# A change to a kernel

A Trainium2 kernel in raw Bass. Each change is traced through the code before it is run; then its result is given, and at the end why.

## The inputs

From the reference program:

~~~python
D_MODEL = 1024
BATCH = 1
SEQ = 256
DEPTH = 2
EPS = 1e-6
SB_HEADS = 8
SB_HEAD_DIM = D_MODEL // 16
SB_WIDTH = SB_HEADS * SB_HEAD_DIM
SB_BLOCK = 128
GLA_HEADS = 4
GLA_DV = D_MODEL // 8
GLA_DK = GLA_DV // 2
GLA_KW = GLA_HEADS * GLA_DK
GLA_VW = GLA_HEADS * GLA_DV
GLA_GATE_RANK = 16
GLA_GATE_NORM = 16.0
GLA_CHUNK = 64
AB_SPLITS = [SB_WIDTH, 2 * SB_WIDTH, 3 * SB_WIDTH,
             3 * SB_WIDTH + GLA_KW, 3 * SB_WIDTH + 2 * GLA_KW,
             3 * SB_WIDTH + 2 * GLA_KW + GLA_VW,
             3 * SB_WIDTH + 2 * GLA_KW + 2 * GLA_VW]
AB_IN = 3 * SB_WIDTH + 2 * GLA_KW + 2 * GLA_VW + GLA_GATE_RANK
AB_MIX = SB_WIDTH + GLA_VW
SGU_WIDTH = 2 * D_MODEL
SGU_GROUPS = 8
SGU_GROUP_DIM = SGU_WIDTH // SGU_GROUPS
SGU_CHUNK = 128
PEER_HEADS = 8
PEER_TOPK = 16
N_KEYS = 128
N_EXPERTS = N_KEYS * N_KEYS
PEER_QDIM = 256
PEER_QHALF = PEER_QDIM // 2
PEER_TOKEN_BLOCK = 128
kernel_name = "hybrid_sb_gla_sgu_peer"
_drawn_inputs = setup_inputs
def setup_inputs(seed: int = 0) -> dict:
    key = jax.random.key(seed)
    ks = jax.random.split(key, 20)
    n_even = (DEPTH + 1) // 2
    n_odd = DEPTH // 2
    nrm = jax.random.normal
    f32 = jnp.float32
    return {
        "x": nrm(ks[0], (BATCH, SEQ, D_MODEL), f32),
        "norm_mix": 1.0 + 0.02 * nrm(ks[1], (DEPTH, D_MODEL), f32),
        "norm_ffn": 1.0 + 0.02 * nrm(ks[2], (DEPTH, D_MODEL), f32),
        "ab_w_in": nrm(ks[3], (n_even, D_MODEL, AB_IN), f32) * D_MODEL ** -0.5,
        "ab_w_alpha2": nrm(ks[4], (n_even, GLA_GATE_RANK, GLA_KW), f32) * GLA_GATE_RANK ** -0.5,
        "ab_b_alpha2": 0.1 * nrm(ks[5], (n_even, GLA_KW), f32),
        "ab_gla_norm": 1.0 + 0.02 * nrm(ks[6], (n_even, GLA_VW), f32),
        "ab_w_out": nrm(ks[7], (n_even, AB_MIX, D_MODEL), f32) * AB_MIX ** -0.5,
        "c_w_in": nrm(ks[8], (n_odd, D_MODEL, 2 * SGU_WIDTH), f32) * D_MODEL ** -0.5,
        "c_v_norm": 1.0 + 0.02 * nrm(ks[9], (n_odd, SGU_WIDTH), f32),
        "c_w_spatial": nrm(ks[10], (n_odd, SGU_GROUPS, SGU_CHUNK, SGU_CHUNK), f32) * SGU_CHUNK ** -0.5,
        "c_b_spatial": 1.0 + 0.02 * nrm(ks[11], (n_odd, SGU_GROUPS, SGU_CHUNK), f32),
        "c_w_out": nrm(ks[12], (n_odd, SGU_WIDTH, D_MODEL), f32) * SGU_WIDTH ** -0.5,
        "peer_w_q": nrm(ks[13], (DEPTH, D_MODEL, PEER_HEADS * PEER_QDIM), f32) * D_MODEL ** -0.5,
        "peer_subkeys": nrm(ks[14], (DEPTH, PEER_HEADS, 2, N_KEYS, PEER_QHALF), f32) * PEER_QHALF ** -0.5,
        "peer_u": nrm(ks[15], (DEPTH, N_EXPERTS, D_MODEL), f32) * D_MODEL ** -0.5,
        "peer_v": nrm(ks[16], (DEPTH, N_EXPERTS, D_MODEL), f32) * PEER_HEADS ** -0.5,
        "final_norm": 1.0 + 0.02 * nrm(ks[17], (D_MODEL,), f32),
    }
def setup_inputs(seed=0):
    import zlib
    import numpy as np
    out = dict(_drawn_inputs(seed))
    spreads = {}
    factors = {}
    for name, (base, spread) in spreads.items():
        noise = np.random.default_rng([zlib.crc32(name.encode()), seed]).standard_normal(out[name].shape)
        drawn = base * np.exp(spread * noise) if base else spread * noise
        out[name] = __import__('jax').numpy.asarray(drawn.astype(out[name].dtype))
    for name, factor in factors.items():
        out[name] = (out[name] * factor).astype(out[name].dtype)
    return out
~~~

## The kernel

This version passes the check below. Parts that the changes do not touch are left out, as marked.

~~~python
import concourse.bass as bass
from concourse import mybir
from collections import namedtuple
from contextlib import ExitStack
P = 128
NBLK = 2
T = P * NBLK
D = 1024
KT = D // P
CH = 512
EPS = 1e-6
SBH, SBD = 8, 64
GH, GDK, GDV, GC = 4, 64, 128, 64
RANK = 16
GATE_NORM = 16.0
SGW, SGG, SGC = 2048, 8, 256
PH, TOPK, NK = 8, 16, 128
# ... lines 18 to 20 left out
SLOTS = 8
STEPS = NE
PARTS = 4
PHEADS = PH // PARTS
PQ = 2 * PHEADS
WB = 4
# ... lines 27 to 29 left out
IDENT_MASKS = 2
MIX_COLS, GLA_COLS, ALPHA_COLS, BIAS_COLS = 0, 2 * KT, 2 * KT + GH, 2 * KT + GH + 2
GAIN_COLS = BIAS_COLS + SGG
VNORM_COLS = GAIN_COLS + 3 * KT
N_COLS = VNORM_COLS + SGW // P
# ... lines 35 to 41 stand in the diff
            "VEC": lambda: 2, "VVEC": lambda: 2,
            "QPROD": lambda: 1, "QDOT": lambda: 1,
            "ZPROJ": lambda: 1, "MIXG": lambda: 1, "MIXT": lambda: 1, "MIXO": lambda: 1,
            }.get(kind, lambda: 0)()
TAKES = {"HTAKE": "TRANSPOSE", "STAKE": "SOUT", "GLATAKE": "GLAT", "QTAKE": "QPROD", "DTAKE": "QDOT", "QMORE": "QPROD", "ZMORE": "ZPROJ", "OMORE": "MIXO",
         "ZTAKE": "ZPROJ", "GTAKE": "MIXG", "TTAKE": "MIXT", "OTAKE": "MIXO"}
PIECES_OF = {"QMORE": 4, "ZMORE": 2, "OMORE": 2}
def first_chunk_holds(layer, m):
    return layer == 0 and m == 0
def chunks_of(kind, args):
    if kind == "QPROD":
        layer, b, m, heads = args
# ... lines 54 to 60 stand in the diff
    return [(hd, kb, 1) for hd in (2 * i - 4, 2 * i - 3) for kb in range(NBLK)]
STICK_BANK = (0, 1, 2, 3, 0, 1)
GAINS = ("ffn0", "ffn1", "final")
ALL = tuple(range(PHEADS))
TILES = 2 * PHEADS
# ... lines 66 to 73 left out
def gather_with(layer, b, *schedules):
# ... lines 75 to 77 left out
    out, at = [("ACC", layer, b)], 0
    for step in range(STEPS):
        if step in behind or step + 1 == STEPS:
            out.append(("GATHER", layer, b, at, step + 1))
            out += behind.get(step, [])
# ... lines 83 to 86 left out
def scored(layer, b, m, heads):
    q = (layer, b, m, heads)
    return [("QPROD", *q)] + [("QMORE", *q, i) for i in range(1, 2 * len(heads))] + [("QTAKE", *q), ("QDOT", *q)]
def projected(at, layer, b, m, gap=2):
# ... lines 91 to 98 left out
def ranked(at, layer, b, hd, gap=1):
# ... lines 100 to 108 left out
def trunk_for(b, gap, order, between={}):
    out = [(0, ("QKEYS", 1))] if b == 0 else []
    out += [(1, ("ADD", 0, b))] + normed(2, "mix1", b) + [(5, ("TRANSPOSE", (b,), "mix1")), (6, ("HTAKE", (b,), "mix1"))]
    at = 7
# ... lines 113 to 133 left out
    for n in range(2):
        steps = [int(at + gap * q) for q in range(O_PIECES)]
        out += [(steps[0], ("MIXO", b, n))] + [(steps[q], ("OMORE", b, n, q)) for q in range(1, O_PIECES)]
        at += gap * O_PIECES
        out += [(steps[-1] + 2, ("OTAKE", b, n))]
    at = steps[-1] + 2
    out += normed(at + 1, "ffn1", b) + [(at + 4, ("TRANSPOSE", (b,), "ffn1")), (at + 5, ("HTAKE", (b,), "ffn1"))]
# ... lines 141 to 146 left out
def parts_of_layer0():
    out = [(0, ("SOUT", 1)), (1, ("STAKE", 1)), (1, ("GLASTAT", 1)), (2, ("GLAMEAN", 1)), (3, ("GLAOUT", 1)),
# ... lines 149 to 151 left out
    out += [(15, ("TRANSPOSE", (1,), "ffn0")), (16, ("HTAKE", (1,), "ffn0"))]
    return (out + projected(12, 0, 0, 1, 1) + ranked(20, 0, 0, 2) + ranked(26, 0, 0, 3)
            + projected(27, 0, 0, 2) + ranked(38, 0, 0, 4, 2) + projected(38, 0, 1, 1, 5) + ranked(50, 0, 0, 5, 2)
            + projected(56, 0, 1, 2, 3) + projected(68, 0, 0, 3, 1.5) + ranked(77, 0, 0, 6) + projected(76, 0, 1, 0, 4)
            + ranked(85, 0, 0, 7, 2) + projected(91, 0, 1, 3, 4) + ranked(97, 0, 1, 0, 2) + ranked(108, 0, 1, 1, 2)
            + ranked(120, 0, 1, 2))
def rest_of_layer0():
    return (ranked(2, 0, 1, 3, 2) + ranked(14, 0, 1, 4, 2) + ranked(26, 0, 1, 5, 2) + ranked(37, 0, 1, 6, 2)
# ... lines 160 to 174 stand in the diff
        + gather_with(0, 1, trunk_for(0, 1.9, Z_ORDER[0]), rest_of_layer0())
        + gather_with(1, 0, ranks_for(0), trunk_for(1, 1.6, Z_ORDER[1], {4: (0, 2), 0: (0, 3)}))
        + gather_with(1, 1, [(1, ("ADD", 1, 0))], parts_for(1), normed(14, "final", 0) + [(16, ("STORE", 0))])
        + [("FINISH",)])
IDS_ORDER = {stage[1:]: k for k, stage in enumerate(s for s in PLAN if s[0] == "GEXP")}
Place = namedtuple("Place", "bank chunk x_writes banks")
def walk():
    bank = chunk = x_writes = 0
    banks, chunks = {}, {}
    for kind, *args in PLAN:
        first = (TAKES[kind], *args[:PIECES_OF.get(kind, len(args))]) if kind in TAKES else (kind, *args)
        banks[kind, *args] = banks[first] if kind in TAKES else bank
        if first == (kind, *args):
            shared = kind == "QPROD" and args[0] == 0 and args[1] == 1 and args[2] > 0
            chunks[first] = chunks["QPROD", 0, 0, *args[2:]] if shared else chunk
        yield kind, args, Place(banks[kind, *args], chunks.get(first, chunk), x_writes, banks)
        bank += banks_of(kind, args)
        chunk += chunks_of(kind, args)
        x_writes += kind in ("ADD", "OADD") or (kind == "OTAKE" and args[1] == 1)
def half_uses(kind, args, places):
    if kind == "ZPROJ":
        return (places["ZMORE", *args, 1], places["ZMORE", *args, 3])
    if kind == "MIXO":
        return tuple(places["OMORE", *args, q] for q in (1, 3, 5, 7))
    if kind == "QPROD":
        last = (0, 1, *args[2:]) if args[0] == 0 else args
# ... lines 201 to 203 left out
def weight_rooms():
# ... lines 205 to 217 left out
    for kind, args, at in walk():
        for i in range(chunks_of(kind, args)):
# ... lines 220 to 222 left out
            for half in range(2):
                if uses is None:
                    room, wait = 2 * (n % 2) + half, "used"
                    used_until[room] = places["OUT", 1, i, 3] if kind == "WOUT" else places[name]
                elif name in kept and half in kept_halves[kept[name]]:
                    room, wait = homes[kept[name]][half], None
# ... lines 229 to 270 left out
def trunk(nc, x_in, cols, ab_w_in, ab_w_rank, ab_w_alpha2, ab_w_out, c_w_in, c_spatial, c_w_out,
# ... lines 272 to 277 left out
    with ctx:
        def sb(name, shape, dt=f32):
            return ctx.enter_context(nc.sbuf_tensor(name, shape, dt))
        def sem(name):
            return ctx.enter_context(nc.semaphore(name))
        x = sb("x", [P, NBLK, D])
        h = sb("h", [P, NBLK, D])
        hT = sb("hT", [P, KT, T])
# ... lines 286 to 290 left out
        scores = sb("scores", [P, 2 * PH * NK])
        scores1 = sb("scores1", [P, 2 * PH * NK])
# ... lines 293 to 295 left out
        keysT = sb("keysT", [P, 2 * PH, NK])
        spatialT = sb("spatialT", [P, SGG, P])
        queries = sb("queries", [P, 3, CH])
        diag = sb("diag", [P, SLOTS, P])
# ... lines 300 to 317 left out
        experts = sb("experts", [P, NBLK, NE], i32)
        gates = sb("gates", [P, NBLK, NE])
        dots = sb("dots", [P, SLOTS])
        gelus = sb("gelus", [P, SLOTS])
        acc = [ctx.enter_context(nc.psum_tensor(f"acc{k}", [P, CH], f32)) for k in range(4)]
        work = [ctx.enter_context(nc.psum_tensor(f"work{k}", [P, CH], f32)) for k in range(WB)]
        def slots(k, n=1):
            return ring[:, :, :].rearrange("p a b -> p (a b)")[:, k * D:(k + n) * D]
        wide_rooms = [weights[:, i // 2, i % 2 * 4:i % 2 * 4 + 4, :] for i in range(4)] + [
            tile.rearrange("p (k n) -> p k n", n=CH) for tile in (scores1[:, :], z[:, SGW:2 * SGW], z[:, 0:SGW])] + [
            more[:, i] for i in range(2)]
        more_rows = more[:, :, :, :].rearrange("p a k n -> p (a k n)")
        first_chunk = z[:, :].rearrange("p (k n) -> p k n", n=CH)
        suffix = stick_masks[:, 0:2, :]
        before = stick_masks[:, 2, :]
        beyond = stick_masks[:, 3, :]
        gain_cols = consts[:, MIX_COLS:MIX_COLS + 2 * KT]
        gla_cols = consts[:, GLA_COLS:GLA_COLS + GH]
        b_alpha = consts[:, ALPHA_COLS:ALPHA_COLS + 2]
        b_spatial = consts[:, BIAS_COLS:BIAS_COLS + SGG]
        gain_final = scores1[:, 0:D]
        prob0 = slots(0).rearrange("p (j t) -> p j t", t=P)
# ... lines 340 to 345 stand in the diff
        kd = more_rows[:, D:D + 768].rearrange("p (c j t) -> p c j t", c=3, j=2)
        v_g = [slots(3)[:, 0:CH], more_rows[:, 3 * D:3 * D + CH]]
        gg = [slots(3)[:, CH:2 * CH], h[:, 1, CH:2 * CH]]
        prob1 = scores1[:, :].rearrange("p (j k t) -> p j k t", k=NBLK, t=P)
        v_sb = spatialT[:, :, :].rearrange("p a b -> p (a b)").rearrange("p (b n) -> p b n", b=NBLK)
        qz = slots(14).rearrange("p (j t) -> p j t", t=T)
# ... lines 352 to 358 stand in the diff
        full = [sem(f"bank_full{k}") for k in range(WB)]
        free = [sem(f"bank_free{k}") for k in range(WB)]
        chunk_in = [sem(f"chunk_in{k}") for k in range(N_ROOMS)]
        half_used = sem("half_used")
        first_chunk_in = sem("first_chunk_in")
        out_full = sem("out_full")
        x_in_sem = [sem(f"x_in{b}") for b in range(NBLK)]
# ... lines 366 to 379 left out
        act_out = sem("act_out")
        dve_out = sem("dve_out")
        experts_ready = sem("experts_ready")
        gates_ready = sem("gates_ready")
        gla_in = sem("gla_in")
        scores_masked = sem("scores_masked")
        gla_states = sem("gla_states")
        scores_full = sem("scores_full")
# ... lines 388 to 393 stand in the diff
        v_ready = sem("v_ready")
        row_in = [sem(f"row_in{k}") for k in range(SLOTS)]
        dots_done = sem("dots_done")
        gate_shifted = sem("gate_shifted")
        gate_exp = sem("gate_exp")
# ... lines 399 to 403 left out
        def await_bank(eng, n):
            eng.wait_ge(full[n % WB], n // WB + 1)
            return work[n % WB]
        def claim_bank(eng, n):
            if n >= WB:
                eng.wait_ge(free[n % WB], n // WB)
            return work[n % WB]
        def await_chunk(eng, n, halves=(0, 1)):
            for half in halves:
                eng.wait_ge(chunk_in[ROOMS[n][half]], 16 * FILLS[n][half])
# ... lines 414 to 421 stand in the diff
            return bank[:, :].rearrange("p (j t) -> p j t", j=n)
        uv_rows = peer_uv.rearrange("l e d -> (l e) d")
        block = ctx.enter_context(nc.Block())
        @block.sync
        def _(sp):
            norms = 0
            room_used = {}
            def filled(n):
                return full[n % WB], n // WB + 1
            def load_chunk(n, src, used, block=0):
                for half in range(2):
                    room = ROOMS[n][half]
                    if LOADS[n][half] == "span" and room == SCORES_ROOM:
                        sp.wait_ge(experts_ready, 1 + IDS_ORDER[0, 1, PH - 1])
                    elif LOADS[n][half] == "span" and room in MORE_ROOMS:
                        sp.wait_ge(*filled(BANKS["GLAREAD", 1]))
                    elif LOADS[n][half] == "span":
                        sp.wait_ge(*filled(max(BANKS["MIXT", block, k] for k in range(4))))
                    elif LOADS[n][half] and room in room_used:
                        sp.wait_ge(*room_used[room])
                    if LOADS[n][half]:
                        sp.dma_start(wide_rooms[room], src[:, 4 * half:4 * half + 4, :]).then_inc(chunk_in[room], 16)
                    room_used[room] = used[half]
            for kind, args, at in walk():
                bank, chunk = at.bank, at.chunk
                if kind == "COLS":
                    for b in range(NBLK):
                        sp.dma_start(x[:, b, :], x_in[0, b * P:(b + 1) * P, :]).then_inc(x_in_sem[b], 16)
                    sp.dma_start(consts[:, :], cols).then_inc(cols_in, 16)
                elif kind == "NORM":
                    norms += len(args[1])
                elif kind == "PROJQK":
# ... lines 454 to 461 stand in the diff
                        sp.dma_start(gv_chunk[:, k * KT // 2:(k + 1) * KT // 2, :], ab_w_in[4][:, k * KT // 2:(k + 1) * KT // 2, :]).then_inc(gv_chunk_in, 16)
                elif kind == "GG" and args[0] == 0:
                    load_chunk(chunk, ab_w_in[5], 2 * [filled(BANKS["GG", 1])])
                elif kind == "WOUT":
                    for n in range(2):
                        load_chunk(chunk + n, ab_w_out[n], 2 * [(out_full, 3 + n)])
                elif kind == "GLAREAD" and args[0] == 0:
                    sp.wait_ge(*filled(bank))
                    sp.wait_ge(gla_states, 2)
                    sp.wait_ge(prob_ready, 2)
                    sp.dma_start(first_chunk, peer_w_q[0, 0]).then_inc(first_chunk_in, 16)
                elif kind == "SPATIAL":
                    sp.wait_ge(*filled(BANKS["SOUT", 1]))
                    sp.dma_start(spatialT[:, :, :], c_spatial).then_inc(spatial_in, 16)
# ... lines 476 to 481 stand in the diff
                    if layer == 1:
                        load_chunk(chunk, peer_w_q[layer, m], 2 * [filled(bank)], b)
                    elif b == 0:
                        load_chunk(chunk, peer_w_q[layer, m], 2 * [filled(BANKS["QPROD", layer, 1, m, heads])])
                elif kind == "ZPROJ":
                    load_chunk(chunk, c_w_in[args[1]], [(half_used, HALVES["ZMORE", *args, 1]), filled(bank)])
                elif kind == "MIXO":
                    b, n = args
                    done = [(half_used, HALVES["OMORE", b, n, q]) for q in (1, 3, 5)] + [filled(bank)]
                    for i in range(2):
                        load_chunk(chunk + i, c_w_out[1 - i if b else i, n], done[2 * i:2 * i + 2], b)
                elif kind == "FINISH":
                    sp.wait_ge(h_ready, norms + 1)
                    sp.dma_start(out[0, (NBLK - 1) * P:, CH:D], h[:, NBLK - 1, CH:D]).then_inc(stored, 16)
                elif kind == "STORE":
                    sp.wait_ge(h_ready, norms)
                    sp.dma_start(out[0, args[0] * P:(args[0] + 1) * P, :], h[:, args[0], :]).then_inc(stored, 16)
            sp.wait_ge(stored, 16 * (NBLK + 1))
        @block.gpsimd
        def _(pool):
# ... lines 502 to 528 left out
            for kind, args, at in walk():
                bank, chunk = at.bank, at.chunk
# ... lines 531 to 534 left out
                elif kind == "GS":
                    for b in range(NBLK):
                        n = bank + b
                        pool.wait_ge(free[n % WB], n // WB + 1)
# ... lines 539 to 542 left out
                elif kind == "GATHER":
                    layer, b, i0, i1 = args
                    for step in range(i0, i1):
                        t = first_step(layer, b) + step
                        pool.wait_ge(experts_ready, 1 + IDS_ORDER[layer, b, step // TOPK])
                        if t == 2:
                            n = BANKS["GV", 1]
                            pool.wait_ge(full[n % WB], n // WB + 1)
# ... lines 551 to 554 left out
                        elif t == 7:
                            n = BANKS["GLAREAD", 1]
                            pool.wait_ge(full[n % WB], n // WB + 1)
# ... lines 558 to 564 left out
        def _(act):
# ... lines 566 to 588 left out
            def take_hT(n, b):
                for half in range(2):
                    w = await_bank(act, n + half)
                    nc.scalar.activation(hT[:, half * 4:half * 4 + 4, b * P:(b + 1) * P], halves(w, 4), ACT.Copy)\
                        .then_inc(free[(n + half) % WB], 1)
# ... lines 594 to 613 left out
            for kind, args, at in walk():
                bank, chunk = at.bank, at.chunk
# ... lines 616 to 618 left out
                elif kind == "PROJQK":
                    for j in range(2):
                        w = await_bank(act, bank + j)
                        nc.scalar.activation(qT[:, 2 * j:2 * j + 2, :], halves(w), ACT.Copy, scale=SBD ** -0.5)\
                            .then_inc(free[(bank + j) % WB], 1)
                    act.wait_ge(masks, N_MASKS)
                    w = halves(await_bank(act, bank + 3))
                    for j in range(2):
                        for r in range(2):
                            rows = slice(64 * r, 64 * r + 64)
                            last = nc.scalar.activation(kz[rows, 4 + 2 * j + r, :], w[rows, j, :], ACT.Copy)
                    last.then_inc(free[(bank + 3) % WB], 1)
                elif kind == "SOFT":
                    stick_soft(args)
                elif kind == "SOFTLN":
                    stick_ln(args)
# ... lines 635 to 643 stand in the diff
                elif kind == "ALPHA":
                    w = await_bank(act, bank)
                    act.wait_ge(cols_in, 16)
                    for j in range(2):
                        last = nc.scalar.activation(za[:, j * T:(j + 1) * T], w[:, j * T:(j + 1) * T], ACT.Identity,
                                                    bias=b_alpha[:, j:j + 1])
                    link(last)
                    act.sem_inc(free[bank % WB], 1)
                    link(nc.scalar.activation(t1, za, ACT.Abs))
                    link(nc.scalar.activation(t1, t1, ACT.Exp, scale=-1.0))
                    nc.scalar.activation(t1, t1, ACT.Ln, bias=1.0).then_inc(act_out, 1)
                elif kind == "GQ":
                    await_dve()
                    nc.scalar.activation(eb, bc, ACT.Exp, scale=1.0 / GATE_NORM)
                    nc.scalar.activation(enb, bc, ACT.Exp, scale=-1.0 / GATE_NORM)
                    nc.scalar.activation(edec, t1, ACT.Exp, scale=1.0 / GATE_NORM).then_inc(act_out, 1)
                elif kind == "GV":
                    w = await_bank(act, bank)
                    nc.scalar.activation(v_g[args[0]], w[:, :], ACT.Copy).then_inc(free[bank % WB], 1)
                elif kind == "GG":
                    w = await_bank(act, bank)
                    nc.scalar.activation(gg[args[0]], w[:, :], ACT.Sigmoid).then_inc(act_out, 1)
                elif kind == "KD":
                    for k in range(2):
                        w = await_bank(act, bank + k)
                        n = 4 if k == 0 else 2
                        dst = kd[:, 2 * k:2 * k + n // 2].rearrange("p c j t -> p (c j t)")
                        nc.scalar.activation(dst, w[:, 0:n * P], ACT.Copy).then_inc(free[(bank + k) % WB], 1)
                elif kind == "GS":
                    for b in range(NBLK):
                        w = await_bank(act, bank + b)
                        nc.scalar.activation(scT[:, b], halves(w, GH), ACT.Copy).then_inc(free[(bank + b) % WB], 1)
                elif kind == "STAKE":
                    b = args[0]
                    w = await_bank(act, bank)
                    nc.scalar.activation(mixT[:, 0:4, b * P:(b + 1) * P], halves(w, 4), ACT.Copy).then_inc(free[bank % WB], 1)
                elif kind == "GLASTAT":
                    b = args[0]
                    w = await_bank(act, at.banks["GLAREAD", b])
# ... lines 683 to 685 left out
                    last.then_inc(act_out, 1)
                elif kind == "GLAMEAN":
                    b = args[0]
                    await_dve()
                    nc.scalar.activation(gla_stat[:, b, 2, :], gla_stat[:, b, 1, :], ACT.Sqrt).then_inc(act_out, 1)
# ... lines 691 to 695 left out
                elif kind == "VEC" and args[0] == "final":
                    for n in range(2):
                        w = await_bank(act, bank + n)
                        link(nc.scalar.activation(gain_final[:, n * CH:(n + 1) * CH], w[:, :], ACT.Copy))
                        act.sem_inc(free[(bank + n) % WB], 1)
                    act.sem_inc(gain_kept, 1)
                elif kind == "HTAKE" and not args[1].startswith("mix"):
                    for k, b in enumerate(args[0]):
                        take_hT(bank + 2 * k, b)
                elif kind == "QTAKE":
                    width = len(args[3]) * 2 * P
                    w = await_bank(act, bank)
# ... lines 708 to 716 stand in the diff
                    nc.scalar.activation(g, g, ACT.Exp).then_inc(gate_exp, 1)
                elif kind == "GATHER":
                    layer, b, i0, i1 = args
                    for step in range(i0, i1):
                        k = (first_step(layer, b) + step) % SLOTS
                        act.wait_ge(dots_done, first_step(layer, b) + step + 1)
                        link(nc.scalar.activation(gelus[:, k:k + 1], dots[:, k:k + 1], ACT.Gelu))
                        link(nc.scalar.activation(gelus[:, k:k + 1], gelus[:, k:k + 1], ACT.Copy,
                                                  scale=gates[:, b, step:step + 1]))
                        nc.scalar.activation(diag[:, k, :], ident[:, :], ACT.Copy, scale=gelus[:, k:k + 1])\
                            .then_inc(diag_ready, 1)
                elif kind == "FINISH":
                    b = NBLK - 1
# ... lines 730 to 732 left out
                    nc.scalar.activation(x[:, b, 0:CH], acc[2 * b][:, :], ACT.Square,
                                         accum_out=squares[:, k:k + 1]).then_inc(act_out, 1)
                    act.wait_ge(rows_used, first_step(2, 0))
                    link(nc.scalar.activation(x[:, b, CH:D], acc[2 * b + 1][:, :], ACT.Square,
                                              accum_out=squares[:, k + 1:k + 2]))
                    await_dve()
                    nc.scalar.activation(roots[:, 1, k:k + 1], squares[:, k + 1:k + 2], ACT.Sqrt, scale=1.0 / D,
                                         bias=roots[:, 0, k:k + 1]).then_inc(act_out, 1)
                    act.wait_ge(last_scale, 1)
                    link(nc.scalar.activation(h[:, b, 0:CH], h[:, b, 0:CH], ACT.Copy, scale=scale[:, k:k + 1]))
                    act.dma_start(out[0, b * P:, 0:CH], h[:, b, 0:CH]).then_inc(stored, 16)
                elif kind == "ZTAKE":
                    w = await_bank(act, bank)
                    cols = slice(args[1] * CH, (args[1] + 1) * CH)
                    nc.scalar.activation(z[:, cols], w[:, :], ACT.Gelu).then_inc(free[bank % WB], 1)
                elif kind == "VNORM":
                    for j in range(4, 8):
                        n = at.banks["ZPROJ", args[0], j]
                        act.wait_ge(free[n % WB], n // WB + 1)
                    k = VNORM_COL + args[0]
                    nc.scalar.activation(mixT[:, :, :].rearrange("p a b -> p (a b)"), z[:, SGW:2 * SGW], ACT.Square,
                                         accum_out=squares[:, k:k + 1]).then_inc(act_out, 1)
                elif kind == "VMEAN":
                    await_dve()
                    k = VNORM_COL + args[0]
                    nc.scalar.activation(roots[:, 1, k:k + 1], roots[:, 0, k:k + 1], ACT.Sqrt).then_inc(act_out, 1)
                elif kind == "TTAKE":
                    w = await_bank(act, bank)
                    nc.scalar.activation(mixT1[:, 4 * args[1]:4 * args[1] + 4, :], halves(w, 4), ACT.Copy)\
                        .then_inc(free[bank % WB], 1)
        @block.vector
        def _(dve):
# ... lines 765 to 771 left out
            def await_act():
                seen["act"] += 1
                dve.wait_ge(act_out, seen["act"])
# ... lines 775 to 780 left out
            def norm_scale(b, name):
# ... lines 782 to 791 left out
                else:
                    n = BANKS["VEC", name, b]
                    for half in range(2):
                        w = await_bank(dve, n + half)
# ... lines 796 to 798 left out
                        if half == 0:
                            last.then_inc(free[n % WB], 1)
                    last.then_inc(h_ready, 1)
                    dve.wait_ge(h_ready, k + 1)
                    dve.sem_inc(free[(n + 1) % WB], 1)
            def take_keys(n0):
                dve.wait_ge(masks, N_MASKS)
                w = halves(await_bank(dve, n0))
                for j in range(2):
                    for r in range(2):
                        rows = slice(64 * r, 64 * r + 64)
                        last = nc.vector.tensor_copy(kz[rows, 2 * j + r, :], w[rows, j, :])
                last.then_inc(free[n0 % WB], 1)
# ... lines 812 to 823 left out
            def gla_take(n, dst):
                w = await_bank(dve, n)
                link(nc.vector.tensor_copy(dst, w[:, :]))
                dve.sem_inc(free[n % WB], 1)
            def gla_silu(n, b):
                await_act()
                link(nc.vector.tensor_tensor(gg[b], gg[b], work[n % WB][:, :], ALU.mult))
                dve.sem_inc(free[n % WB], 1)
            def gla_gated():
                await_act()
                for hd in range(GH):
                    j, rows = hd // 2, slice(64 * (hd % 2), 64 * (hd % 2) + 64)
# ... lines 836 to 845 left out
            def gla_carry(n0, chunks):
                for n, c in enumerate(chunks, n0):
                    w = await_bank(dve, n)
                    for j in range(2):
                        for r in range(2):
                            rows = slice(64 * r, 64 * r + 64)
# ... lines 852 to 861 left out
                    dve.sem_inc(free[n % WB], 1)
# ... lines 863 to 866 left out
            def gla_norm(n, b):
# ... lines 868 to 874 left out
                last.then_inc(free[n % WB], 1)
# ... lines 876 to 936 left out
            for kind, args, at in walk():
                bank, chunk = at.bank, at.chunk
# ... lines 939 to 961 left out
                elif kind == "HTAKE" and args[1].startswith("mix"):
                    dve.wait_ge(cols_in, 16)
                    g0 = int(args[1] == "mix1") * KT
                    for n in range(bank, bank + 2 * len(args[0])):
                        half, b = (n - bank) % 2, args[0][(n - bank) // 2]
                        g = g0 + half * 4
                        w = await_bank(dve, n)
                        nc.vector.tensor_tensor(hT[:, half * 4:half * 4 + 4, b * P:(b + 1) * P], halves(w, 4),
                                                gain_cols[:, g:g + 4].unsqueeze(2).to_broadcast([P, 4, P]), ALU.mult)\
                            .then_inc(free[n % WB], 1)
                elif kind == "GLAOUT":
                    b = args[0]
                    gla_norm(at.banks["GLAREAD", b], b)
                elif kind == "GLAMEAN":
                    gla_mean(args[0])
                elif kind == "GLATAKE":
                    b = args[0]
                    w = await_bank(dve, bank)
                    nc.vector.tensor_tensor(mixT[:, 4:8, b * P:(b + 1) * P], halves(w, GH),
                                            gla_cols.unsqueeze(2).to_broadcast([P, GH, P]), ALU.mult)\
                        .then_inc(free[bank % WB], 1)
                elif kind == "OADD":
                    b = args[0]
                    for n in range(2):
                        dve.wait_ge(out_full, 2 * b + n + 1)
                        xs = x[:, b, n * CH:(n + 1) * CH]
# ... lines 988 to 991 left out
                elif kind == "NSCALE":
                    norm_scale(args[1], args[0])
                elif kind == "DTAKE":
                    layer, b, m, heads = args
                    for hd in heads:
# ... lines 997 to 1003 stand in the diff
                        n = scores_bank[layer, b, hd]
                        dve.wait_ge(free[n % WB], n // WB + 1)
                        top_first(*keys)
                    elif part == 1:
                        top_second(*keys)
                        pair_sums(rows)
# ... lines 1010 to 1015 left out
                    elif part == 4:
                        pick(rows, 0)
                    else:
                        pick(rows, 1)
# ... lines 1020 to 1030 left out
                elif kind == "ADD":
# ... lines 1032 to 1034 left out
                    nc.vector.tensor_copy(x[:, b, CH:D], acc[2 * b + 1][:, :]).then_inc(x_ready, 1)
                elif kind == "FINISH":
# ... lines 1037 to 1044 left out
                    nc.vector.scalar_tensor_tensor(h[:, b, CH:D], acc[2 * b + 1][:, :], scale[:, k:k + 1],
                                                   gain_final[:, CH:D], ALU.mult, ALU.mult).then_inc(h_ready, 1)
# ... lines 1047 to 1051 left out
                elif kind == "VSCALE":
                    b, half = args
# ... lines 1054 to 1058 left out
                    for i in range(2):
                        w = await_bank(dve, n + i)
                        v = z[:, SGW + (2 * half + i) * CH:SGW + (2 * half + i + 1) * CH]
                        last = nc.vector.scalar_tensor_tensor(v, v, scale[:, k:k + 1], w[:, :], ALU.mult, ALU.mult)
                        if i == 0:
                            last.then_inc(free[n % WB], 1)
                    last.then_inc(v_ready, 1)
                    dve.wait_ge(v_ready, 2 * b + half + 1)
                    dve.sem_inc(free[(n + 1) % WB], 1)
                elif kind == "GTAKE":
                    b, k = args
                    n = at.banks["ZPROJ", b, k]
                    dve.wait_ge(free[n % WB], n // WB + 1)
                    w = await_bank(dve, bank)
# ... lines 1073 to 1076 left out
                    last.then_inc(free[bank % WB], 1)
                elif kind == "OTAKE":
                    b, n = args
                    w = await_bank(dve, bank)
                    xs = x[:, b, n * CH:(n + 1) * CH]
                    link(nc.vector.tensor_tensor(xs, xs, w[:, :], ALU.add))
                    dve.sem_inc(free[bank % WB], 1)
# ... lines 1084 to 1086 left out
        def _(pe):
# ... lines 1088 to 1090 left out
            def make_hT(n, b):
                seen["norm"] += 1
                pe.wait_ge(h_ready, seen["norm"])
                for half in range(2):
# ... lines 1095 to 1098 left out
                    last.then_inc(full[(n + half) % WB], 1)
            def fill_transposed(n, src):
# ... lines 1101 to 1103 left out
                last.then_inc(full[n % WB], 1)
            def spread(n0, col):
                pe.wait_ge(cols_in, 16)
                for n in range(2):
# ... lines 1108 to 1112 left out
                    last.then_inc(full[(n0 + n) % WB], 1)
            def own_copies(n, count):
                for k in range(n, n + count):
                    pe.wait_ge(free[k % WB], k // WB + 1)
            def wide(n, wt, cols, tiles=range(CH // P)):
                width = cols.stop - cols.start
                per = CH // width
                for i, t in enumerate(tiles):
# ... lines 1121 to 1126 left out
                    if i % per == per - 1 or i == len(tiles) - 1:
                        last.then_inc(full[(n + i // per) % WB], 1)
            def tall(n, chunk, src, b, q=0, pieces=1):
                ks = range(q * KT // pieces, (q + 1) * KT // pieces)
                wt = await_chunk(pe, chunk, sorted({k // 4 for k in ks}))
                w = work[n % WB] if q else claim_bank(pe, n)
                for k in ks:
                    last = nc.tensor.matmul(w[:, :], src[:, k, b * P:(b + 1) * P], wt[k],
                                            start=(k == 0), stop=(k == KT - 1))
                if q == pieces - 1:
                    last.then_inc(full[n % WB], 1)
                elif q == pieces // 2 - 1:
                    last.then_inc(half_used, 1)
            def query_tile(n, chunk, layer, b, m, heads, i=0):
                if first_chunk_holds(layer, m):
                    pe.wait_ge(first_chunk_in, 16)
                    wt = [first_chunk[:, k, :] for k in range(KT)]
                else:
                    wt = await_chunk(pe, chunk)
                w = work[n % WB] if i else claim_bank(pe, n)
                t = 2 * heads[0] + i
                for k in range(KT):
                    last = nc.tensor.matmul(w[:, i * P:(i + 1) * P], wt[k][:, t * P:(t + 1) * P],
                                            hT[:, k, b * P:(b + 1) * P], start=(k == 0), stop=(k == KT - 1))
                if i == 2 * len(heads) - 1:
                    last.then_inc(full[n % WB], 1)
            def sgu_out(n, chunk, b, q=0):
                i = q * 2 // O_PIECES
                kh = 1 - i if b else i
                for k in (2 * kh, 2 * kh + 1):
                    own_copies(BANKS["MIXT", b, k], 1)
                each = 2 * KT // O_PIECES
                wt = await_chunk(pe, chunk + i, (each * q % KT // 4,))
                w = work[n % WB] if q else claim_bank(pe, n)
                for k in range(each * q, each * (q + 1)):
                    last = nc.tensor.matmul(w[:, :], mixT1[:, kh * KT + k % KT, :], wt[k % KT],
                                            start=(k == 0), stop=(k == 2 * KT - 1))
                if q == O_PIECES - 1:
# ... lines 1165 to 1170 stand in the diff
                for k in range(KT):
                    last = nc.tensor.matmul(w[0:RANK, 0:T], w_rank[:, k, :], hT[:, k, :], start=(k == 0), stop=(k == KT - 1))
                last.then_inc(full[n % WB], 1)
            def gate_logits(n):
                w = claim_bank(pe, n)
# ... lines 1176 to 1178 left out
                last.then_inc(full[n % WB], 1)
            def gla_keys(n0):
                pe.wait_ge(gla_in, 1)
                for k in range(2):
                    w = claim_bank(pe, n0 + k)
# ... lines 1184 to 1186 left out
                    last.then_inc(full[(n0 + k) % WB], 1)
            def gla_sums(n0, chunks):
                for n, c in enumerate(chunks, n0):
                    w = claim_bank(pe, n)
# ... lines 1191 to 1193 left out
                    last.then_inc(full[n % WB], 1)
            def gla_scores(n0):
                for b in range(NBLK):
# ... lines 1197 to 1200 left out
                    last.then_inc(full[(n0 + b) % WB], 1)
            def gla_values(n, b):
                w = claim_bank(pe, n)
                for k in range(KT):
                    if k % (KT // 2) == 0:
                        pe.wait_ge(gv_chunk_in, 16 * (2 * k // KT + 1))
                    last = nc.tensor.matmul(w[:, :], hT[:, k, b * P:(b + 1) * P], gv_chunk[:, k, :],
                                            start=(k == 0), stop=(k == KT - 1))
                last.then_inc(full[n % WB], 1)
            def gla_out(n, b):
# ... lines 1211 to 1222 left out
                last.then_inc(full[n % WB], 1)
# ... lines 1224 to 1243 left out
            def stick_out(n, b):
                pe.wait_ge(prob_ready, BATCHES if b else 2)
                w = claim_bank(pe, n)
                for j in range(4):
                    for r in range(2):
                        hd = 2 * j + r
                        rows, cols = slice(64 * r, 64 * r + 64), slice(hd * SBD, (hd + 1) * SBD)
                        for kb in range(b + 1):
                            prob = prob1[:, hd, kb, :] if b else prob0[:, hd, :]
                            last = nc.tensor.matmul(w[rows, j * P:(j + 1) * P], v_sb[:, kb, cols], prob,
                                                    start=(kb == 0), stop=(kb == b))
                last.then_inc(full[n % WB], 1)
            pe.wait_ge(masks, IDENT_MASKS)
            for kind, args, at in walk():
                bank, chunk = at.bank, at.chunk
                if kind == "PROJQK":
# ... lines 1260 to 1267 stand in the diff
                    stick_score(args[0])
                elif kind == "STICKE":
                    stick_sums(args[0])
                elif kind == "RANK":
                    gate_input(bank)
                elif kind == "ALPHA":
                    own_copies(at.banks["RANK",], 1)
                    gate_logits(bank)
                elif kind == "GQ":
                    wide(bank, await_chunk(pe, chunk), slice(0, T), range(0, 2))
                elif kind == "GK":
                    wide(bank, await_chunk(pe, at.chunk - 1), slice(0, T), range(2, 4))
                elif kind == "GG":
                    tall(bank, chunk - args[0], hT, args[0])
                elif kind == "GV":
                    gla_values(bank, args[0])
                elif kind == "KD":
                    gla_keys(bank)
                elif kind == "GS":
                    gla_scores(bank)
                elif kind == "KV":
                    own_copies(at.banks["KD",], 2)
# ... lines 1290 to 1297 stand in the diff
                    gla_out(bank, args[0])
                elif kind == "GLAT":
                    b = args[0]
                    own_copies(at.banks["GLAREAD", b], 1)
                    fill_transposed(bank, og[b])
                elif kind == "OUT":
                    b, n, q = args
                    own_copies(BANKS["GLAT" if q >= 2 else "SOUT", b], 1)
                    wt = await_chunk(pe, at.chunk - 2 + n, (q // 2,))
                    for k in range(q * KT // 4, (q + 1) * KT // 4):
                        last = nc.tensor.matmul(acc[2 * b + n][:, :], mixT[:, k, b * P:(b + 1) * P], wt[k],
                                                start=(k == 0), stop=(k == KT - 1))
                    if q == 3:
                        last.then_inc(out_full, 1)
                elif kind == "TRANSPOSE":
                    for k, b in enumerate(args[0]):
                        make_hT(bank + 2 * k, b)
                elif kind == "HTAKE":
                    own_copies(bank, 2 * len(args[0]))
                elif kind == "QPROD":
                    query_tile(bank, chunk, *args)
                elif kind == "QMORE":
                    query_tile(bank, chunk, *args)
                elif kind == "QDOT":
                    layer, b, m, heads = args
# ... lines 1323 to 1328 left out
                    last.then_inc(full[bank % WB], 1)
# ... lines 1330 to 1357 left out
                elif kind == "MIXG":
# ... lines 1359 to 1365 left out
                    last.then_inc(full[bank % WB], 1)
# ... lines 1367 to 1404 left out
    arrays, args = {}, []
# ... lines 1406 to 1413 left out
~~~

## The check

Each version is built for the chip and then run in the instruction-level simulator with its race detector on. The run must end, and the outputs must be finite and agree with the reference within bounds. A version can fail by a data race, a semaphore race, a deadlock, NaN or inf, wrong values, a read of memory that it has not written, or a refusal by the build. The simulator fills memory that was never written with NaN and refuses most reads of bytes that still belong to an earlier tile. The race detector takes semaphore waits and drains, with what follows from them, as order. Queue order serves between TensorE's matmuls and transposes, except in the row-tile case below; on another engine it does not order a compute instruction's write after an earlier compute instruction's read, whatever the distance. It also counts as data races, when nothing orders them, two engines on one PSUM bank and 32-partition quadrant, reads included; two matmuls from different row tiles of one tiling mode into one bank and quadrant; and two Pool instructions in which different Q7 cores both read or both write the same 16 partitions, the cores being counted from each operand's start partition. A wait on an engine's compute instruction covers its earlier compute instructions. Most reads of SBUF or PSUM bytes last written under another tensor's name are refused, padding included.

## Change 1, to the kernel above

~~~diff
--- before.py
+++ after.py
@@ -35,7 +35,7 @@
 LAST_COL = 11
 VNORM_COL = 14
 def banks_of(kind, args):
-    return {"TRANSPOSE": lambda: 2 * len(args[0]), "PROJQK": lambda: 4, "PROJV": lambda: NBLK,
+    return {"TRANSPOSE": lambda: 2 * len(args[0]), "PROJQK": lambda: 4, "PROJV": lambda: 1,
             "RANK": lambda: 1, "ALPHA": lambda: 1, "GQ": lambda: 1, "GK": lambda: 1, "GG": lambda: 1, "GV": lambda: 1,
             "KD": lambda: 2, "GS": lambda: NBLK, "KV": lambda: 2 if args[0] == 0 else 1, "SOUT": lambda: 1,
             "GLAREAD": lambda: 1, "GLAT": lambda: 1,
@@ -54,7 +54,7 @@
         return int(layer == 1 or (b == 0 and not first_chunk_holds(layer, m)))
     if kind in ("GG", "GV"):
         return int(kind == "GG" and args[0] == 0)
-    return {"PROJQK": 2, "PROJV": 1, "GQ": 1, "WOUT": 2, "ZPROJ": 1, "MIXO": 2}.get(kind, 0)
+    return {"PROJQK": 2, "GQ": 1, "WOUT": 2, "ZPROJ": 1, "MIXO": 2}.get(kind, 0)
 def in_batch(i):
     if i < 2:
         return [(hd, 0, 0) for hd in range(4 * i, 4 * i + 4)]
@@ -160,15 +160,15 @@
             + ranked(48, 0, 1, 7, 2))
 PLAN = ([("COLS",)] + normed_now("mix0", 0) + normed_now("mix0", 1) + transposed("mix0", 0, 1)
         + [("PROJQK",), ("STICKZ", 0), ("STICKZ", 1), ("SOFT", 0), ("SOFTLN", 0), ("LOG", 0), ("SOFT", 1), ("SOFTLN", 1),
-           ("LOG", 1), ("PROJV",), ("RANK",), ("QKEYS", 0), ("STICKE", 0), ("ALPHA",), ("STICKE", 1), ("GQ",), ("GK",),
-           ("GG", 0), ("KD",), ("GG", 1), ("GS",), ("GV", 0), ("WOUT",), ("SOUT", 0), ("STAKE", 0), ("KV", 0),
+           ("LOG", 1), ("PROJV", 0), ("RANK",), ("STICKE", 0), ("ALPHA",), ("STICKE", 1), ("GQ",), ("GK",),
+           ("GG", 0), ("KD",), ("GG", 1), ("GS",), ("GV", 0), ("QKEYS", 0), ("WOUT",), ("SOUT", 0), ("STAKE", 0), ("KV", 0),
            ("OUT", 0, 0, 0), ("OUT", 0, 0, 1), ("GLAREAD", 0), ("OUT", 0, 1, 0), ("OUT", 0, 1, 1),
            ("GLASTAT", 0), ("GLAMEAN", 0), ("GLAOUT", 0), ("GLAT", 0), ("GLATAKE", 0), ("OUT", 0, 0, 2), ("OUT", 0, 0, 3), ("OUT", 0, 1, 2), ("OUT", 0, 1, 3),
            ("VEC", "ffn0", 0), ("STICKZ", 2), ("STICKZ", 3), ("OADD", 0), *normed_now("ffn0", 0),
            ("TRANSPOSE", (0,), "ffn0"), ("HTAKE", (0,), "ffn0")]
         + scored(0, 0, 0, (0,)) + [("DTAKE", 0, 0, 0, (0,)), ("STICKZ", 4), ("STICKZ", 5), ("SOFT", 2, 3, 4, 5)]
         + ranked_now(0, 0, 0)
-        + [("SOFTLN", 2, 3, 4, 5), ("GV", 1), ("LOG", 2, 3, 4, 5)] + scored(0, 0, 0, (1,))[:-1]
+        + [("SOFTLN", 2, 3, 4, 5), ("GV", 1), ("PROJV", 1), ("LOG", 2, 3, 4, 5)] + scored(0, 0, 0, (1,))[:-1]
         + [("STICKE", 2), ("STICKE", 3), ("KV", 1), ("QDOT", 0, 0, 0, (1,)), ("DTAKE", 0, 0, 0, (1,)),
            ("STICKE", 4), ("STICKE", 5), ("GLAREAD", 1)]
         + gather_with(0, 0, parts_of_layer0())
@@ -340,6 +340,7 @@
         kin = slots(1)[:, 0:2 * T].rearrange("p (j t) -> p j t", t=T)
         kdz = slots(2)[:, 0:768].rearrange("p (c j t) -> p c j t", c=3, j=2)
         resets = slots(2)[:, 768:768 + T]
+        v_chunk = [scores1[:, :].rearrange("p (k n) -> p k n", n=CH), scores[:, :].rearrange("p (k n) -> p k n", n=CH)]
         gv_chunk = slots(4, 4).rearrange("p (k n) -> p k n", n=CH)
         kz = slots(8, 2).rearrange("p (j t) -> p j t", t=T)
         qT = slots(10).rearrange("p (j t) -> p j t", t=T)
@@ -352,7 +353,8 @@
         state = slots(15)[:, 0:768].rearrange("p (c j t) -> p c j t", c=3, j=2)
         scT = more_rows[:, 0:D].rearrange("p (b j t) -> p b j t", b=NBLK, j=GH)
         og = [more_rows[:, 2 * D:2 * D + CH], h[:, 1, 0:CH]]
-        za, t1, la, bc = (scores[:, k * CH:(k + 1) * CH] for k in range(4))
+        za, t1, la, bc = (keysT[:, 4 * k:4 * k + 4, :].rearrange("p a n -> p (a n)") for k in range(4))
+        first_scores = diag[:, 0:2, :].rearrange("p a n -> p (a n)")
         eb, enb, edec = (z[:, k * CH:(k + 1) * CH] for k in range(3))
         stick = [z[:, 1536 + i * CH:1536 + (i + 1) * CH] for i in range(2)] + [slots(12, 2)[:, i * CH:(i + 1) * CH] for i in range(4)]
         mixT1 = mixT[:, :, :].rearrange("p a b -> p (a b)").rearrange("p (k t) -> p k t", t=P)
@@ -388,6 +390,7 @@
         soft_ready = sem("soft_ready")
         sums_full = sem("sums_full")
         gv_chunk_in = sem("gv_chunk_in")
+        v_chunk_in = sem("v_chunk_in")
         log_ready = sem("log_ready")
         exp_ready = sem("exp_ready")
         prob_ready = sem("prob_ready")
@@ -414,8 +417,11 @@
             return [wide_rooms[ROOMS[n][k // 4]][:, k % 4, :] for k in range(KT)]
         def first_step(layer, b):
             return (2 * layer + b) * STEPS
-        def score_rows(layer, b):
-            return scores1[:, :] if (layer, b) == (0, 1) else scores[:, :]
+        def score_rows(layer, b, hd, n=1):
+            if (layer, b, hd) == (0, 0, 0):
+                return first_scores
+            rows = scores1 if (layer, b) == (0, 1) else scores
+            return rows[:, 2 * hd * NK:2 * (hd + n) * NK]
         def head_of(tile, b, hd):
             return tile[:, b, hd * TOPK:(hd + 1) * TOPK]
         def halves(bank, n=2):
@@ -454,8 +460,9 @@
                     for j in range(2):
                         load_chunk(chunk + j, ab_w_in[j], 2 * [filled(bank + 2 * j + 1)])
                     sp.dma_start(w_rank[:, :, :], ab_w_rank).then_inc(consts_in, 16)
-                elif kind == "PROJV":
-                    load_chunk(chunk, ab_w_in[2], 2 * [filled(bank + 1)])
+                elif kind == "PROJV" and args[0] == 0:
+                    for half in range(2):
+                        sp.dma_start(v_chunk[half], ab_w_in[2][:, 4 * half:4 * half + 4, :]).then_inc(v_chunk_in, 16)
                 elif kind == "GQ":
                     load_chunk(chunk, ab_w_in[3], 2 * [filled(BANKS["GK",])])
                     for k in range(2):
@@ -476,6 +483,8 @@
                 elif kind == "QKEYS":
                     if args[0]:
                         sp.wait_ge(*filled(BANKS["QDOT", 0, 1, 3, ALL]))
+                    else:
+                        sp.wait_ge(act_out, 2)
                     sp.dma_start(keysT[:, :, :], peer_keys[args[0]]).then_inc(keys_in, 16)
                 elif kind == "QPROD" and not first_chunk_holds(args[0], args[2]):
                     layer, b, m, heads = args
@@ -635,9 +644,8 @@
                 elif kind == "STICKE":
                     stick_prob(args[0])
                 elif kind == "PROJV":
-                    for b in range(NBLK):
-                        w = await_bank(act, bank + b)
-                        nc.scalar.activation(v_sb[:, b, :], w[:, :], ACT.Copy).then_inc(free[(bank + b) % WB], 1)
+                    w = await_bank(act, bank)
+                    nc.scalar.activation(v_sb[:, args[0], :], w[:, :], ACT.Copy).then_inc(free[bank % WB], 1)
                 elif kind == "RANK":
                     w = await_bank(act, bank)
                     nc.scalar.activation(alphaT[:, :], w[0:RANK, 0:T], ACT.Copy).then_inc(free[bank % WB], 1)
@@ -708,9 +716,9 @@
                     nc.scalar.activation(queries[:, QUERIES[*args,], 0:width], w[:, 0:width], ACT.Copy).then_inc(free[bank % WB], 1)
                 elif kind == "DTAKE":
                     layer, b, m, heads = args
-                    width, at0 = len(heads) * 2 * NK, (m * PHEADS + heads[0]) * 2 * NK
+                    width = len(heads) * 2 * NK
                     w = await_bank(act, bank)
-                    nc.scalar.activation(score_rows(layer, b)[:, at0:at0 + width], w[:, 0:width], ACT.Copy).then_inc(free[bank % WB], 1)
+                    nc.scalar.activation(score_rows(layer, b, m * PHEADS + heads[0], len(heads)), w[:, 0:width], ACT.Copy).then_inc(free[bank % WB], 1)
                 elif kind == "GEXP":
                     act.wait_ge(gate_shifted, 1 + IDS_ORDER[tuple(args)])
                     g = head_of(gates, args[1], args[2])
@@ -997,7 +1005,7 @@
                         scores_bank[layer, b, m * PHEADS + hd] = bank
                 elif kind == "TOPK":
                     layer, b, hd, part = args
-                    rows = score_rows(layer, b)[:, 2 * hd * NK:2 * (hd + 1) * NK]
+                    rows = score_rows(layer, b, hd)
                     keys = (rows.rearrange("p (g n) -> p g n", n=NK), top, topi, 2)
                     pairs = (rows.unsqueeze(1), best[:, :].unsqueeze(1), where[:, :].unsqueeze(1), 1)
                     if part == 0:
@@ -1165,6 +1173,15 @@
                     last.then_inc(full[n % WB], 1)
                 elif q % 2:
                     last.then_inc(half_used, 1)
+            def values(n, b):
+                w = claim_bank(pe, n)
+                for half in range(2):
+                    pe.wait_ge(v_chunk_in, 16 * (half + 1))
+                    for k in range(4):
+                        kk = 4 * half + k
+                        last = nc.tensor.matmul(w[:, :], hT[:, kk, b * P:(b + 1) * P], v_chunk[half][:, k, :],
+                                                start=(kk == 0), stop=(kk == KT - 1))
+                last.then_inc(full[n % WB], 1)
             def gate_input(n):
                 w = claim_bank(pe, n)
                 pe.wait_ge(consts_in, 16 * N_CONSTS)
@@ -1260,8 +1277,7 @@
                     for k in range(2):
                         wide(bank + 2 * k, await_chunk(pe, chunk + k), slice(0, T))
                 elif kind == "PROJV":
-                    for b in range(NBLK):
-                        tall(bank + b, chunk, hT, b)
+                    values(bank, args[0])
                 elif kind == "STICKZ":
                     if args[0] == 0:
                         own_copies(at.banks["PROJQK",], 4)
@@ -1290,8 +1306,7 @@
                     own_copies(BANKS["GV", args[0]], 1)
                     gla_sums(bank, (0, 1) if args[0] == 0 else (2,))
                 elif kind == "SOUT":
-                    if args[0] == 0:
-                        own_copies(at.banks["PROJV",], NBLK)
+                    own_copies(at.banks["PROJV", args[0]], 1)
                     stick_out(bank, args[0])
                 elif kind == "GLAREAD":
                     own_copies(BANKS["GV", args[0]], 1)
~~~

### Trace

1. The hunks in order.
- `banks_of`: PROJV takes 1 bank instead of 2; it now appears twice, so the total is unchanged.
- `chunks_of`: PROJV no longer counts a chunk; later chunk numbers drop by 1.
- PLAN: `("PROJV", 0)` early, `("PROJV", 1)` after `("GV", 1)`; `("QKEYS", 0)` moves behind `("GV", 0)`.
- New `v_chunk`: views of `scores1` and `scores`, each [128, 4, 512].
- `za, t1, la, bc` move from `scores` to `keysT`; new `first_scores` in `diag[:, 0:2, :]`.
- New semaphore `v_chunk_in`.
- `score_rows` takes `hd, n`; head (0, 0, 0) goes to `first_scores`.
- SP, PROJV 0: two DMAs into `v_chunk`, both `then_inc(v_chunk_in, 16)`.
- SP, QKEYS 0: new `sp.wait_ge(act_out, 2)` before the `keysT` load.
- ACT, PROJV: one bank into `v_sb[:, args[0], :]`.
- ACT DTAKE and DVE TOPK: call the new `score_rows`.
- PE: new `values(n, b)`, called at PROJV.
- PE, SOUT: `own_copies(at.banks["PROJV", args[0]], 1)`.

2. Shapes and operands. `scores` is [128, 2·8·128] = 2048 columns, so `k n` with n = 512 gives 4 rows, matching `ab_w_in[2][:, 4*half:4*half+4, :]`. In `values`, kk runs 0..3 on `v_chunk[0]` and 4..7 on `v_chunk[1]`, with `start` at 0 and `stop` at 7; the output is 512 columns, one bank. `keysT[:, 4k:4k+4, :]` is 512 columns, and k = 0..3 fills all 16 rows. With PHEADS = 2, `first_scores` has 256 columns and DTAKE (0,0,0,(0,)) has width 256. For heads ALL at m = 3, hd = 6 and n = 2 give columns 1536:2048, the old `at0` range. No SBUF tensor is added; one semaphore is.

3. The `v_chunk_in` counts. SP issues
`sp.dma_start(v_chunk[half], ...).then_inc(v_chunk_in, 16)` for half = 0 and 1 with no wait between them. PE runs `pe.wait_ge(v_chunk_in, 16 * (half + 1))`: 16 before reading `scores1`, 32 before reading `scores`. Does 16 mean that half 0 has landed? Nothing holds the second DMA until the first completes, or until PE has passed its wait for 16. The Trainium skill, "DMA: Bandwidth & Descriptors", states that HWDGE completion is not FIFO per issuing engine. It also warns that with two DMAs in flight on one semaphore, the later one's early engine completions can fill the count meant for the earlier one. So 16 can be formed from, say, 12 increments of half 0 and 4 of half 1, and the matmuls kk = 0..3 then read `scores1` with partitions missing. The wait for 32 is sound, as both DMAs must be complete. At PROJV 1 the count stands at 32 and both waits are trivially met.

4. Does the passing code disagree with step 3? `gla_values` has `pe.wait_ge(gv_chunk_in, 16 * (2 * k // KT + 1))`, which is 16 at k = 0 and 32 at k = 4, and GQ fills `gv_chunk` in a `for k in range(2):` loop on one semaphore. The hunk ends at the `for` line and the listing resumes with the DMA at line 462. Old lines 454 to 461 count out as: `for j`, `load_chunk`, `w_rank` DMA, `elif PROJV`, `load_chunk`, `elif GQ`, `load_chunk`, `for k`. That is eight lines, so no wait sits between the two `gv_chunk` DMAs. The passing kernel thus has the same two-DMA form. What differs is the timing: the `gv_chunk` DMAs are issued at GQ and first awaited at GV 0, after GK, GG 0, KD, GG 1 and GS. By then the count has most likely reached 32. GG 0's `chunk_in` wait belongs to a later SP DMA. The detector accepted that form, so step 3 is a hazard on the chip, but it is not shown to be flagged by the check.

5. The `keysT` reuse. ALPHA on ACT writes `za` and `t1`; GQ on ACT reads `bc` and `t1`:
`activation(eb, bc, ...)`, `activation(enb, bc, ...)`, `activation(edec, t1, ...).then_inc(act_out, 1)`.
The QKEYS 0 DMA overwrites all 16 rows of `keysT` after `sp.wait_ge(act_out, 2)`. The printed increments of `act_out` in PLAN order are ALPHA (the Ln), GQ (`edec`), then GG 0. If ALPHA is 1 and GQ is 2, the wait covers every ACT read and, through `await_dve()`, the DVE writes of `la`, `bc`, `t1` before it. Is ALPHA the first increment? Two `normed_now("mix0", ·)` stages come earlier. ACT's code for them is in lines 566 to 618, left out. The semaphores in lines 366 to 379 are left out as well; the printed ones show the soft stages with their own `soft_ready`, `exp_ready`. FINISH, VNORM and VMEAN use `act_out` for squares and roots, which raises the question for the norms, and the printed lines do not decide it.

6. Other SP waits before QKEYS 0. GG 0's `load_chunk` waits `room_used[room]`. With PROJV gone, chunks are PROJQK 0 and 1, GQ 2, GG 3; by `2 * (n % 2) + half`, GG 0 takes rooms 2 and 3, last used by chunk 1, `filled(bank + 3)` of PROJQK. That is far earlier than GQ, so the `act_out` wait alone protects `keysT`. DVE reads of `bc` or `t1` after GQ would be in lines left out.

7. Lifetimes of `v_chunk`. `scores` holds half 1 until PROJV 1. DTAKE (0,0,0,(0,)) precedes it and now goes to `diag`. DTAKE (0,0,0,(1,)) writes `scores[:, 256:512]` after `await_bank` on a QDOT that PE issues after PROJV 1; ACT's own `await_bank` at PROJV 1 already covers those matmuls. `prob1` lies in `scores1`: batches 2 to 5 have flag 1 in `in_batch`, and `stick_prob` runs at STICKE 2 onward, behind ACT's PROJV 1 wait. Whether SOFT or LOG write `scores1` earlier is in lines left out. Later DMAs into room 4 wait `experts_ready` for (0, 1, 7), long after.

8. `hT` at PROJV 1. `values(n, 1)` reads `hT[:, kk, 128:256]`. HTAKE (0,) "ffn0" rewrote only columns 0:128; HTAKE (1,) comes in the gather, after `await_bank` on a later TRANSPOSE. Block 1 still holds mix0, as GV 1 needs too.

9. `first_scores` in `diag`. ACT writes it at DTAKE; DVE waits `free[n % WB]` at TOPK part 0. ACT's first GATHER write `diag[:, 0, :]` follows GEXP's `gate_shifted` wait and `dots_done`, the latter behind the TOPK reads. Any earlier use of `diag` as scratch is not printed.

10. Banks. All numbers come from `walk()`. Each PROJV bank is claimed by PE, filled, and freed by ACT. PROJV 1 claims the bank four back: VEC(2), TRANSPOSE(2), QPROD, QDOT, GV 1, PROJV 1 puts it on the second TRANSPOSE bank, freed at HTAKE. GV 0 and SOUT 0 shift by one and claim banks freed by earlier stages. No cycle appears. SOUT 1 waits for the `v_sb[:, 1]` copy; `v_sb[:, 0]` was covered at SOUT 0.

11. Weighing. First in time is the wait for 16 on `v_chunk_in`, which mixed increments can meet; step 4 shows the identical unprotected form already accepted by the check. Second is the hard-coded `act_out` count of 2, a data race on `keysT` if the norms increment it, undecided by the printed lines. The other places close. The riskiest new access is the QKEYS 0 load over `bc` and `t1`, closed on the printed increments by `sp.wait_ge(act_out, 2)` meeting GQ's `edec` increment. The forecast is a pass, with a data race as the main alternative.

Verdict before the run: it passes the check (chance of passing: 57 in 100).

### Result

The version failed with a semaphore race.

~~~text
SemaphoreRace: PE (I-9478) waits for semaphore $147 v_chunk_in >= 16, which can be met by SP (I-60) (incremented it to 16) and also by SP (I-61) (incremented it to 32): on hardware the wait may pass after either.
~~~

## Trying a fix

Step 3 found this fault: I-60 and I-61 are the two unordered SP loads on v_chunk_in, and PE's I-9478 waits for 16. One semaphore per half cures it and keeps the halves separate; the same form at gv_chunk_in is mended by waiting for both loads.

~~~diff
--- before.py
+++ after.py
@@ -391,5 +391,5 @@
         sums_full = sem("sums_full")
         gv_chunk_in = sem("gv_chunk_in")
-        v_chunk_in = sem("v_chunk_in")
+        v_chunk_in = [sem(f"v_chunk_in{k}") for k in range(2)]
         log_ready = sem("log_ready")
         exp_ready = sem("exp_ready")
@@ -463,5 +463,5 @@
                 elif kind == "PROJV" and args[0] == 0:
                     for half in range(2):
-                        sp.dma_start(v_chunk[half], ab_w_in[2][:, 4 * half:4 * half + 4, :]).then_inc(v_chunk_in, 16)
+                        sp.dma_start(v_chunk[half], ab_w_in[2][:, 4 * half:4 * half + 4, :]).then_inc(v_chunk_in[half], 16)
                 elif kind == "GQ":
                     load_chunk(chunk, ab_w_in[3], 2 * [filled(BANKS["GK",])])
@@ -1177,5 +1177,5 @@
                 w = claim_bank(pe, n)
                 for half in range(2):
-                    pe.wait_ge(v_chunk_in, 16 * (half + 1))
+                    pe.wait_ge(v_chunk_in[half], 16)
                     for k in range(4):
                         kk = 4 * half + k
@@ -1221,5 +1221,5 @@
                 for k in range(KT):
                     if k % (KT // 2) == 0:
-                        pe.wait_ge(gv_chunk_in, 16 * (2 * k // KT + 1))
+                        pe.wait_ge(gv_chunk_in, 16 * 2)
                     last = nc.tensor.matmul(w[:, :], hT[:, k, b * P:(b + 1) * P], gv_chunk[:, k, :],
                                             start=(k == 0), stop=(k == KT - 1))
~~~

Each v_chunk semaphore now has one load and one meaning for 16, and PROJV 1 finds both already met. The wait for 32 on gv_chunk_in counts both of its loads, which SP issues without depending on GV, so no deadlock arises. One semaphore is added. The main remaining risk is the count of 2 on act_out before the keysT load, which rests on left-out norm code; a pass is somewhat more likely. Chance of passing: 71 in 100.

The patched version passed the check.

The run confirms that one semaphore per half removes the race; on a chip the patched version was not run. The `v_chunk` hunks cure the fault and keep each half's separate wait. The `gv_chunk_in` hunk was not tested alone, and the check accepted the old form.

## Why change 1 failed

The rule: a wait for less than the total of two DMAs is a semaphore race when the second DMA's increments are ordered neither after that wait nor after the increments it counted, and nothing before that wait orders the waiter after either DMA, even if a later wait counts both. The Trainium skill, "DMA: Bandwidth & Descriptors", reports stale partitions from this on trn2, so a chip can be harmed too. Before the change, PROJV went through `load_chunk` and `await_chunk`, where each room has its own `chunk_in[room]` and each half is awaited there at its own fill count.

The trace in hindsight. Step 3 found the fault exactly: "Nothing holds the second DMA until the first completes". Step 4 then discounted it: "The detector accepted that form, so step 3 is a hazard on the chip, but it is not shown to be flagged by the check." Step 11 hardened this into "the identical unprotected form already accepted by the check".

The assumption was that equal form means equal ordering. Step 4 itself noted the difference: GK, GG 0, KD, GG 1 and GS lie between the `gv_chunk` loads and their first wait, with GG 0's wait on later SP loads among them. Likely the detector takes that as order, which no run tested. For `v_chunk`, SP issues both halves in the PROJV 0 stage itself, and no printed PE wait before `values` concerns a later SP DMA.

Step 5's doubt was no fault for the check: the patched version keeps `sp.wait_ge(act_out, 2)` and passed. Step 11 therefore also named the wrong access as the riskiest: it was PE's read of `v_chunk[0]`, not the QKEYS 0 load.

To carry over. Where a change adds two DMAs in flight on one semaphore and a wait below their total, check whether anything orders the second DMA's increments after the first's or after that wait, or orders the waiter after either DMA before that wait; if nothing does, it is a semaphore race. A similar form elsewhere in passing code does not clear it, since its waiter may be ordered differently.
